# A change to a kernel

A Trainium2 kernel in Tile. Each change is traced through the code before it is run; then its result is given, and at the end why.

## The inputs

From the reference program:

~~~python
D_MODEL = 1024
BATCH = 1
SEQ = 1024
DEPTH = 2
DEC_BATCH = 1
DEC_SEQ = 32
PAST_LEN = 512
CHUNK = 64
N_A = DEPTH // 2
N_B = DEPTH - N_A
HG_HEADS = 8
HG_DK = D_MODEL // HG_HEADS
HG_DV = D_MODEL // HG_HEADS
GLA_BLOCK = 16
DA_HEADS = 8
DA_HEAD_DIM = D_MODEL // (2 * DA_HEADS)
Q_BLOCK = 128
NUM_BUCKETS = 32
MAX_DISTANCE = 256
D_FF = 2816
CONV_W = 3
PLE_DIM = 256
EPS = 1e-6
kernel_name = 'yoco_hgrn2_diffattn_streaming_step'
_drawn_inputs = setup_inputs
def setup_inputs(seed: int = 0) -> dict:
    key = jax.random.key(seed)
    ks = jax.random.split(key, 32)
    nrm = jax.random.normal
    f32 = jnp.float32
    d = {}
    d['x_prompt'] = nrm(ks[0], (BATCH, SEQ, D_MODEL), f32)
    d['x_sample'] = nrm(ks[1], (DEC_BATCH, DEC_SEQ, D_MODEL), f32)
    d['cache_k'] = nrm(ks[2], (DEC_BATCH, PAST_LEN, DA_HEADS, 2 * DA_HEAD_DIM), f32)
    d['cache_v'] = nrm(ks[3], (DEC_BATCH, PAST_LEN, DA_HEADS, 2 * DA_HEAD_DIM), f32)
    d['state_hgrn'] = 0.5 * nrm(ks[4], (N_A, DEC_BATCH, HG_HEADS, HG_DK, HG_DV), f32)
    d['state_conv'] = nrm(ks[5], (DEPTH, DEC_BATCH, CONV_W - 1, D_FF), f32)
    d['p_prompt'] = nrm(ks[6], (DEPTH, BATCH, SEQ, PLE_DIM), f32)
    d['p_sample'] = nrm(ks[7], (DEPTH, DEC_BATCH, DEC_SEQ, PLE_DIM), f32)
    sd = D_MODEL ** -0.5
    d['g_norms'] = 1.0 + 0.02 * nrm(ks[8], (DEPTH, 4, D_MODEL), f32)
    d['w_in_a'] = sd * nrm(ks[9], (N_A, D_MODEL, 4 * D_MODEL), f32)
    d['lb_raw'] = 0.5 * nrm(ks[10], (N_A, D_MODEL), f32)
    d['g_hg'] = 1.0 + 0.02 * nrm(ks[11], (N_A, D_MODEL), f32)
    d['w_out_a'] = sd * nrm(ks[12], (N_A, D_MODEL, D_MODEL), f32)
    d['g_kv'] = 1.0 + 0.02 * nrm(ks[13], (D_MODEL,), f32)
    d['w_kv'] = sd * nrm(ks[14], (D_MODEL, 2 * D_MODEL), f32)
    d['rel_bias'] = 0.2 * nrm(ks[15], (NUM_BUCKETS, DA_HEADS), f32)
    d['w_q_b'] = sd * nrm(ks[16], (N_B, D_MODEL, D_MODEL), f32)
    d['lam_b'] = 0.1 * nrm(ks[17], (N_B, 4, DA_HEAD_DIM), f32)
    d['g_subln'] = 1.0 + 0.02 * nrm(ks[18], (N_B, D_MODEL), f32)
    d['w_out_b'] = sd * nrm(ks[19], (N_B, D_MODEL, D_MODEL), f32)
    d['w_ffn_in'] = sd * nrm(ks[20], (DEPTH, D_MODEL, 2 * D_FF), f32)
    d['conv_w'] = (CONV_W ** -0.5) * nrm(ks[21], (DEPTH, CONV_W, D_FF), f32)
    d['conv_b'] = 0.01 * nrm(ks[22], (DEPTH, D_FF), f32)
    d['w_ffn_out'] = (D_FF ** -0.5) * nrm(ks[23], (DEPTH, D_FF, D_MODEL), f32)
    d['w_ple'] = (PLE_DIM ** -0.5) * nrm(ks[24], (DEPTH, PLE_DIM, D_MODEL), f32)
    d['w_ple_gate'] = sd * nrm(ks[25], (DEPTH, D_MODEL, D_MODEL), f32)
    return d
def setup_inputs(seed=0):
    import zlib
    import numpy as np
    out = dict(_drawn_inputs(seed))
    spreads = {}
    factors = {'g_hg': 2.773, 'g_kv': 2.721, 'lam_b': 3.009, 'g_subln': 5.621, 'conv_b': 6.932}
    for name, (base, spread) in spreads.items():
        noise = np.random.default_rng([zlib.crc32(name.encode()), seed]).standard_normal(out[name].shape)
        drawn = base * np.exp(spread * noise) if base else spread * noise
        out[name] = __import__('jax').numpy.asarray(drawn.astype(out[name].dtype))
    for name, factor in factors.items():
        out[name] = (out[name] * factor).astype(out[name].dtype)
    return out
~~~

## The kernel

This version passes the check below. Parts that the changes do not touch are left out, as marked.

~~~python
import math
from contextlib import ExitStack, contextmanager
import numpy as np
import concourse.bass as bass
import concourse.tile as tile
from concourse import mybir
from concourse._compat import with_exitstack
F32 = mybir.dt.float32
F32R = mybir.dt.float32r
I32 = mybir.dt.int32
AF = mybir.ActivationFunctionType
ALU = mybir.AluOpType
PSUM = bass.MemoryType.PSUM
DRAM = bass.MemoryType.DRAM
P = 128
D = 1024
KD = D // P
SEQ = 1024
DEC = 32
PAST = 512
T = SEQ + DEC
H = 8
DFF = 2816
NFF = DFF // P
PLE = 256
EPS = 1e-6
NB = T // 32
NCH = SEQ // P
GT = [(0, 384), (384, 384), (768, 288)]
NA = 5
PV, EB = 3, 4
PT = 2
PVA = 7
FRATE, GRATE, LAG = 1.6, 1.3, 3
HT = T // 2
YT = [(0, HT), (HT, GT[2][0] - HT), GT[2]]
OUT = [[2 * i, 2 * i + 1] for i in range(8)] + [[16, 17, 18], [19, 20, 21]]
NEG = -3.0e38
LAM_INIT = 0.8 - 0.6 * math.exp(-0.3 * 1)
MUL, ADD, SUB = ALU.mult, ALU.add, ALU.subtract
class Trunk:
    def __init__(self, ctx, tc, io):
        self.ctx, self.tc, self.nc, self.io = ctx, tc, tc.nc, io
        self.uid = 0
    def nm(self, s):
        self.uid += 1
        return f"{s}_{self.uid}"
    def sb(self, pool, shape, dt, tag):
        return pool.tile(shape, dt, tag=tag, name=self.nm(tag))
    def setup(self):
        nc, tc, ctx, io = self.nc, self.tc, self.ctx, self.io
        self.cp = ctx.enter_context(tc.tile_pool(name="cp", bufs=1))
        self.wp = ctx.enter_context(tc.tile_pool(name="wp", bufs=1))
        self.xp = None
        self.pd = ctx.enter_context(tc.tile_pool(name="pd", bufs=3, space=PSUM))
        self.dp = ctx.enter_context(tc.tile_pool(name="dp", bufs=1, space=DRAM))
        self.wbase = [(self.wp, f"w{i}") for i in range(6)]
        cp = self.cp
        self.ones = cp.tile([P, P], F32, name="ones")
        nc.gpsimd.memset(self.ones, 1.0)
        self.eps = cp.tile([P, 1], F32, name="eps")
        nc.gpsimd.memset(self.eps, EPS)
        self.ident = cp.tile([P, P], F32, name="ident")
        self.gc = cp.tile([P, 12, KD], F32, name="gc")
        nc.sync.dma_start(self.gc, io["gvec"])
        self.ffc = cp.tile([P, 2, NFF, 6], F32, name="ffc")
        self.co = [cp.tile([P, NFF, 4], F32, name=f"co{i}") for i in range(2)]
    def G(self, i):
        return self.gc[:, i, :]
    def right(self, name, bufs):
        return self.tc.alloc_tile_pool(name=self.nm(name), bufs=bufs, side="right", reuse_waits="tile")
    def raw(self):
        return self.wp.tile([P, 1152], F32, tag="raw", name=self.nm("raw"), bufs=2)
    def slab(self):
        pool, tag = self.wslots[self.wnext % len(self.wslots)]
        self.wnext += 1
        return pool.tile([P, 1024], F32R, tag=tag, name=self.nm("ws"), bufs=1)
    def piece(self, src, gain=None, kk=8, eng=None, parts=1):
        nc = self.nc
        raw = self.raw()[:, 0:1024]
        wh, wl = self.slab(), self.slab()
        c, kp = 1024 // parts, kk // parts
        for i in range(parts):
            w = slice(i * c, i * c + c)
            nc.sync.dma_start(raw[:, w], src[:, w])
            if gain is not None:
                r3 = raw[:, w].rearrange("p (k f) -> p k f", k=kp)
                g3 = gain[:, i * kp:i * kp + kp].unsqueeze(2).broadcast_to([P, kp, 1024 // kk])
                (eng or nc.gpsimd).tensor_tensor(r3, r3, g3, MUL)
            nc.scalar.copy(wh[:, w], raw[:, w])
            nc.vector.tensor_tensor(wl[:, w], raw[:, w], wh[:, w].bitcast(F32), SUB)
        return wh, wl
    def mm3(self, ps, terms, start=True, stop=True, more=False):
        mm = self.nc.tensor.matmul
        n = len(terms)
        for i, (wh, wl, xh, xl) in enumerate(terms):
            mm(ps, wh, xh, start=start and i == 0, stop=False, skip_group_check=more)
            mm(ps, wh, xl, start=False, stop=False, skip_group_check=more)
            mm(ps, wl, xh, start=False, stop=stop and i == n - 1, skip_group_check=more)
    def ln_exp(self):
        self.tc.keep_in_program_order(self.nc.scalar.preload_act_table_set("natural_log_exp_and_others"))
    def psd(self):
        return self.pd.tile([P, 512], F32, tag="d", name=self.nm("psd"))
    def psm(self, tag="m"):
        if tag == "o":
            self.half = 256 - self.half
            return self.po[:, self.half:self.half + 256]
        return self.pm.tile([P, 512], F32, tag=tag, name=self.nm("ps" + tag), bufs=self.pmb[tag])
    @contextmanager
    def phase(self, name, bufs, more_w, **psum):
        with self.tc.tile_pool(name=self.nm(name), bufs=bufs, reuse_waits="tile") as pool:
            with self.tc.tile_pool(name=self.nm("pm"), bufs=1, space=PSUM, reuse_waits="tile") as self.pm:
                self.pmb = psum
                self.wslots = self.wbase + [(pool, f"x{i}") for i in range(2 * more_w)]
                self.wnext = 0
                yield pool
    def unit(self, w, x, t, nk=KD, w0=0, ps=None):
        n = GT[t][1]
        ps = (ps or self.psd())[:, :n]
        wh, wl = w
        self.mm3(ps, [(wh[:, (w0 + k) * P:(w0 + k + 1) * P], wl[:, (w0 + k) * P:(w0 + k + 1) * P],
                       x[0][k][t][:, :n], x[1][k][t][:, :n]) for k in range(nk)])
        return ps
    def unit_g(self, w, x, t):
        n = GT[t][1]
        ps = self.psd()[:, :n]
        wh, wl = w
        for a in (0, 4):
            self.mm3(ps, [(wh[:, k * P:(k + 1) * P], wl[:, k * P:(k + 1) * P], x[0][k][t], x[1][k][t])
                          for k in range(a, a + 4)], a == 0, a == 4)
            yield
        return ps
    def split(self, src, hi, lo):
        self.nc.scalar.copy(hi, src)
        self.nc.vector.tensor_tensor(lo, src, hi.bitcast(F32), SUB)
    def xtile(self, t):
        return self.xp.tile([P, GT[t][1]], F32R, tag=f"x{t}", name=self.nm(f"x{t}"), bufs=16)
    def rstd(self, acc, out, d, tag="r"):
        nc = self.nc
        n = acc.shape[-1]
        ps = self.psm(tag)[:, :n]
        nc.tensor.matmul(ps, self.ones, acc, start=True, stop=True)
        nc.scalar.activation(out, ps, AF.Ln, bias=self.eps, scale=1.0 / d)
        nc.scalar.activation(out, out, AF.Exp, scale=-0.5)
    def rstd_ps(self, acc, d, tag="m"):
        nc = self.nc
        ps = self.psm(tag) if tag != "d" else self.psd()
        ps = ps[:, :acc.shape[-1]]
        nc.tensor.matmul(ps, self.ones, acc, start=True, stop=True)
        nc.scalar.activation(ps, ps, AF.Ln, bias=self.eps, scale=1.0 / d)
        nc.scalar.activation(ps, ps, AF.Exp, scale=-0.5)
        return ps
    def sumsq(self, acc, src, first, tmp_pool, eng=None, tag="sq", w=384):
        nc = self.nc
        n = src.shape[-1]
        if first:
            nc.scalar.activation(acc, src, AF.Square)
        else:
            sq = tmp_pool.tile([P, w], F32, tag=tag, name=self.nm("sq"), bufs=2)[:, :n]
            nc.scalar.activation(sq, src, AF.Square)
            (eng or nc.gpsimd).tensor_tensor(acc, acc, sq, ADD)
    def rcol(self, R, rc, tmp):
        for i in range(9):
            m = P if i < 8 else DEC
            self.nc.vector.tensor_tensor_reduce(tmp[:m, 0:m], R[:m, i * P:i * P + m], self.ident[:m, 0:m], 1.0, 0.0,
                                                MUL, ADD, rc[:m, i:i + 1])
    def store_x(self, t, k, y, acc, tmp_pool, new=False):
        if new:
            self.x[0][k][t] = self.xtile(t)
            self.x[1][k][t] = self.xtile(t)
        hi, lo = self.x[0][k][t], self.x[1][k][t]
        self.split(y, hi, lo)
        if acc is not None:
            self.sumsq(acc, y, k == 0, tmp_pool)
    def og_load(self, og, h0, nh, ts):
        w = sum(GT[t][1] for t in ts)
        t0 = GT[ts[0]][0]
        raw = self.raw()[:, 0:nh * w].rearrange("p (h n) -> p h n", h=nh)
        self.nc.sync.dma_start(raw, self.ogd[h0:h0 + nh, :, t0:t0 + w].rearrange("h p n -> p h n"))
        for t in ts:
            for i in range(nh):
                self.og_split(og, h0 + i, t, raw[:, i, GT[t][0] - t0:GT[t][0] - t0 + GT[t][1]])
    def og_split(self, og, h, t, src):
        og[0][h][t], og[1][h][t] = self.xtile(t), self.xtile(t)
        self.split(src, og[0][h][t], og[1][h][t])
    def half_unit(self, w, og, j, h0, t, stop=True):
        n = GT[t][1]
        ps = self.psd()[:, :n]
        wh, wl = w[j // 2]
        o = (j % 2) * 512
        self.mm3(ps, [(wh[:, o + i * P:o + i * P + P], wl[:, o + i * P:o + i * P + P],
                       og[0][h0 + i][t], og[1][h0 + i][t]) for i in range(4)], stop=stop)
        return ps
    def mixer_first(self, wsrc):
# ... lines 195 to 198 left out
        self.og_load(og, 3, 1, [0, 1, 2])
        w = [self.piece(wsrc[0, 0]), self.piece(wsrc[0, 1])]
        self.og_load(og, 0, 3, [1])
        w.append(self.piece(wsrc[0, 2]))
        self.og_load(og, 0, 3, [2])
        for t, j in [(t, j) for js in (range(0, 6), range(6, 8)) for t in range(3) for j in js]:
            if (t, j) == (2, 3):
                w.append(self.piece(wsrc[0, 3]))
            if True:
                ps = self.half_unit(w, og, j, 0, t)
                m[j][t] = self.xtile(t)
                nc.scalar.copy(m[j][t].bitcast(F32), ps)
                yield
        self.og, self.m = og, m
    def mixer_last(self, o):
        for t, (t0, n) in enumerate(GT):
            if t < 2:
                self.og_load(self.og, 4, 3, [t])
            self.og_split(self.og, 7, t, o[:, t0:t0 + n])
    def mixer_out(self, l, wsrc, gpost, resid, yp):
        nc, tc, io = self.nc, self.tc, self.io
        with tc.tile_pool(name=self.nm("mo"), bufs=1, reuse_waits="tile") as mp:
            acc = [mp.tile([P, n], F32, tag=f"acc{t}", name=self.nm("acc")) for t, (_, n) in enumerate(GT)]
            xacc = self.new_acc()
            w = [self.piece(wsrc[1, jp]) for jp in range(4)]
            self.og_load(self.og, 4, 3, [2])
            ple = self.ple_load(l, mp)
            y = [[None] * 3 for _ in range(KD)]
            for ks in ((4, 5, 6, 7), (0, 1, 2, 3)):
                for i in (1, 2):
                    for k in ks:
                        y[k][i] = yp.tile([P, YT[i][1]], F32, tag=f"y{k}{i}", name=self.nm("y"))
            for k in range(KD):
                y[k][0] = yp.tile([P, YT[0][1]], F32, tag=f"y{k}0", name=self.nm("y"))
            g_in = self.G(4 * l + 2)
            def unit(t, j):
                ps = self.half_unit(w, self.og, j, 4, t, t < 2)
                m = self.m[j][t].bitcast(F32)
                if t == 2:
                    nc.tensor.matmul(ps, self.ident, m, start=False, stop=True)
                    m = y[j][2]
                    nc.scalar.copy(m, ps)
                else:
                    nc.vector.tensor_tensor(m, ps, m, ADD)
                with tc.high_priority():
                    self.sumsq(acc[t], m, j == 0, mp)
            rm, rx = [None] * 3, [None] * 3
            def norm_m(t):
                self.ln_exp()
                rm[t] = self.rstd_ps(acc[t], D)
                t0, n = GT[t]
                for j in range(KD):
                    m = y[j][2] if t == 2 else self.m[j][t].bitcast(F32)
                    x0 = mp.tile([P, 384], F32, tag="x0", name=self.nm("x0"), bufs=4)[:, :n]
                    nc.sync.dma_start(x0, resid[j][:, t0:t0 + n])
                    nc.vector.scalar_tensor_tensor(m, m, gpost[:, j:j + 1], rm[t], MUL, MUL)
                    nc.vector.tensor_tensor(m, m, x0, ADD)
                    nc.sync.dma_start(self.xm[j][:, t0:t0 + n], m)
                    self.sumsq(xacc[t], m, j == 0, mp, tag="sqx")
            def norm_x(t):
                rx[t] = self.rstd_ps(xacc[t], D)
                t0, n = GT[t]
                for j in range(KD):
                    m = y[j][2] if t == 2 else self.m[j][t].bitcast(F32)
                    for i, (y0, ny) in enumerate(YT):
                        a, b = max(t0, y0), min(t0 + n, y0 + ny)
                        if a < b:
                            nc.vector.scalar_tensor_tensor(y[j][i][:, a - y0:b - y0], m[:, a - t0:b - t0],
                                                           g_in[:, j:j + 1], rx[t][:, a - t0:b - t0], MUL, MUL)
            with tc.manual_schedule(engines={mybir.EngineType.PE}):
                for t, j in [(t, j) for t in range(3) for j in range(KD)]:
                    unit(t, j)
# ... lines 271 to 276 left out
                for j in self.ple(mp, *ple):
                    if j == 0:
                        norm_m(2)
                    if j == 1:
                        norm_x(1)
                        self.xp.release()
                        out = self.operands(y)
                        next(out)
                    if j == 5:
                        with tc.high_priority():
                            norm_x(2)
        return out
    def ple_load(self, l, pool):
        io = self.io
        ple = []
        for k in range(2):
            raw = self.raw()[:, 0:T]
            self.nc.sync.dma_start(raw, io["pT"][l, k])
            ph, pl = [pool.tile([P, T], F32R, tag="ple", name=self.nm("ple"), bufs=4) for _ in range(2)]
            self.split(raw, ph, pl)
            ple.append((ph, pl))
        return ple, [self.piece(io["wple"][l, k]) for k in range(2)]
    def ple(self, pool, ple, wpl):
        nc = self.nc
        for j in range(KD):
            js = slice(j * P, (j + 1) * P)
            pe = pool.tile([P, T], F32, tag="pe", name=self.nm("pe"), bufs=2)
            for t, (t0, n) in enumerate(GT):
                ps = self.psd()[:, :n]
                self.mm3(ps, [(wpl[k][0][:, js], wpl[k][1][:, js],
                               ple[k][0][:, t0:t0 + n], ple[k][1][:, t0:t0 + n]) for k in range(2)])
                with self.tc.high_priority():
                    nc.scalar.copy(pe[:, t0:t0 + n], ps)
            nc.sync.dma_start(self.ped[j], pe)
            yield j
    def new_acc(self):
        return [self.np_.tile([P, n], F32, tag=f"xacc{t}", name=self.nm("xacc")) for t, (_, n) in enumerate(GT)]
    def layer_end(self, l, wsrc, gpost, resid, last):
        tc = self.tc
        with self.phase("ff", 1, 2, m=4, r=1) as fp:
            with tc.tile_pool(name=self.nm("yp"), bufs=1, reuse_waits="tile") as yp:
                self.p1 = fp.tile([P, HT], F32, tag="p1", name=self.nm("p1"))
                for i in range(4):
                    fp.tile([P, 1024], F32R, tag=f"x{i}", name=self.nm("ws"), bufs=1)
                b = self.mixer_out(l, wsrc, gpost, resid, yp)
                w = self.weights7(l, 0)
                b = next(b)
            with tc.tile_pool(name=self.nm("rp"), bufs=1, reuse_waits="tile") as rp:
                ready = self.ffn_in(l, w, b, fp, rp)
                self.opb.release()
                self.opa.release()
                self.xp = self.right("xp", 16)
                with tc.tile_pool(name=self.nm("fo"), bufs=1, reuse_waits="tile") as f2:
                    self.ffn_out(l, rp, f2, ready, last)
    def operands(self, y):
        nc = self.nc
        out = {}
        def alloc(op, ps):
            for p in ps:
                out[p] = [[op.tile([P, HT], F32R, tag=f"b{p}{k}{i}", name=self.nm(f"b{p}")) for i in range(2)]
                          for k in range(4)]
        cut = YT[1][1]
        parts = slice(0, cut), slice(cut, HT)
        def b(kh, hf, k, i):
            return y[4 * kh + k][1 + i] if hf else y[4 * kh + k][0][:, parts[i]]
        def put(p, kh, hf, i=None):
            for k in range(4):
                c = slice(0, HT) if i is None else parts[i]
                self.split(y[4 * kh + k][0] if i is None else b(kh, hf, k, i), *[o[:, c] for o in out[p][k]])
        def sums(i):
            put(3, 1, 1, i)
            for k in range(4):
                b11, b12, b22 = b(0, 0, k, i), b(0, 1, k, i), b(1, 1, k, i)
                nc.vector.tensor_tensor(b11, b12, b11, SUB)
                nc.vector.tensor_tensor(b12, b22, b12, SUB)
                nc.vector.tensor_tensor(b22, b22, b11, SUB)
            put(6, 1, 1, i)
        def sum4(i):
            for k in range(4):
                nc.vector.tensor_tensor(b(1, 0, k, i), b(1, 0, k, i), b(1, 1, k, i), SUB)
        self.opa = self.right("opa", 1)
        alloc(self.opa, (1, 3, 2, 6))
        put(1, 0, 0)
        put(2, 1, 0)
        sums(0)
        sum4(0)
        yield
        sums(1)
        self.opb = self.right("opb", 1)
        alloc(self.opb, (7, 5, 4))
        for i in range(2):
            put(7, 0, 1, i)
        put(5, 0, 0)
        sum4(1)
        put(4, 1, 0)
        yield out
    def weights7(self, l, ft):
        nc = self.nc
        rg, ru = self.raw(), self.raw()
        nc.sync.dma_start(rg[:, 0:1024], self.io["wfi"][l, ft])
        nc.sync.dma_start(ru[:, 0:1024], self.io["wfi"][l, NFF + ft])
        a11, a12, a21, a22 = rg[:, 0:512], rg[:, 512:1024], ru[:, 0:512], ru[:, 512:1024]
        out = {p: self.slab() for p in (1, 6, 2, 7, 5, 4, 3)}
        def put(p, src):
            self.split(src, out[p][:, 0:512], out[p][:, 512:1024])
        put(1, a11)
        put(4, a22)
        nc.vector.tensor_tensor(a22, a21, a22, ADD)
        nc.vector.tensor_tensor(a21, a11, a21, SUB)
        nc.vector.tensor_tensor(a11, a22, a11, SUB)
        put(6, a11)
        put(2, a12)
        put(7, a21)
        put(5, a22)
        nc.vector.tensor_tensor(a12, a12, a11, SUB)
        put(3, a12)
        return out
    def ffn_in(self, l, a, b, fp, rp):
        nc, tc = self.nc, self.tc
        pieces = [slice(0, HT // 2), slice(HT // 2, HT)]
        def row():
            return rp.tile([P, T + 4], F32, tag="y", name=self.nm("y"), bufs=8)
        for ft in range(NFF):
            a = self.weights7(l, ft) if ft else a
            cv = self.ffc[:, l, ft, :]
            def prod(p, ps, more=False):
                w = a[p]
                for s, n in enumerate(pieces):
                    self.mm3(ps[s], [(w[:, k * P:k * P + P], w[:, 512 + k * P:512 + k * P + P],
                                      b[p][k][0][:, n], b[p][k][1][:, n]) for k in range(4)], not more, True, more)
            def add(out, ps, other):
                with tc.high_priority():
                    nc.vector.tensor_tensor(out, ps, other, ADD)
            X = [self.psm()[:, 0:HT // 2] for _ in range(2)]
            prod(1, X)
            p1 = fp.tile([P, HT], F32, tag="p1", name=self.nm("p1"))
            gp = row()
            with tc.high_priority():
                for s, n in enumerate(pieces):
                    nc.scalar.copy(p1[:, n], X[s])
            nc.gpsimd.memset(gp[:, 0:2], 0.0)
            nc.gpsimd.tensor_copy(gp[:, 1026:1028], cv[:, 4:6])
            Y = [self.psm()[:, 0:HT // 2] for _ in range(2)]
            uu = row()
            u2, u3 = uu[:, 0:HT], uu[:, HT:T]
            for p in (2, 6) if ft == 0 else (6, 2):
                if p == 6:
                    prod(6, Y)
                    for s, n in enumerate(pieces):
                        add(u2[:, n], Y[s], p1[:, n])
                else:
                    prod(2, X, more=True)
                    with tc.high_priority():
                        for s, n in enumerate(pieces):
                            nc.scalar.copy(gp[:, 2 + n.start:2 + n.stop], X[s])
            prod(7, Y, more=True)
            for s, n in enumerate(pieces):
                add(u3[:, n], Y[s], p1[:, n])
            Z = [self.psd()[:, 0:HT // 2] for _ in range(2)]
            prod(5, Z)
            u = row()
            for s, n in enumerate(pieces):
                add(u[:, HT + n.start:HT + n.stop], Z[s], u3[:, n])
            prod(4, Y, more=True)
            for s, n in enumerate(pieces):
                add(u[:, n], Y[s], p1[:, n])
            prod(3, Z, more=True)
            if ft == NFF - 1:
                ready = self.out_operands(l, OUT[0], row, lambda: self.raw()[:, 0:T])
            n0, n1 = pieces
            e = SEQ - HT - n1.start
            add(gp[:, 2 + HT:2 + HT + n1.start], Z[0], u2[:, n0])
            add(gp[:, 2 + HT + n1.start:2 + SEQ], Z[1][:, 0:e], u2[:, n1.start:n1.start + e])
            add(gp[:, 4 + SEQ:4 + T], Z[1][:, e:], u2[:, n1.start + e:HT])
            nc.gpsimd.tensor_copy(self.co[l][:, ft, 0:2], gp[:, 1024:1026])
            nc.gpsimd.tensor_copy(self.co[l][:, ft, 2:4], gp[:, 1058:1060])
            c = row()[:, 0:T + 2]
            nc.scalar.activation(c, gp[:, 0:T + 2], AF.Identity, bias=cv[:, 3:4], scale=cv[:, 0:1])
            nc.vector.scalar_tensor_tensor(c, gp[:, 1:T + 3], cv[:, 1:2], c, MUL, ADD)
            nc.vector.scalar_tensor_tensor(c, gp[:, 2:T + 4], cv[:, 2:3], c, MUL, ADD)
            nc.scalar.activation(c, c, AF.Silu)
            nc.vector.tensor_tensor(u[:, 0:SEQ], u[:, 0:SEQ], c[:, 0:SEQ], MUL)
            nc.vector.tensor_tensor(u[:, SEQ:T], u[:, SEQ:T], c[:, SEQ + 2:], MUL)
            nc.sync.dma_start(self.hd[ft], u[:, 0:T])
        nc.sync.dma_start(self.io["conv"][l], self.co[l])
        return ready
    def out_operands(self, l, grp, row, raw):
        hs, wos = [], []
        for ft in grp:
            r = raw()
            self.nc.sync.dma_start(r, self.hd[ft])
            hs.append([row()[:, 0:T].bitcast(F32R) for _ in range(2)])
            self.split(r, *hs[-1])
            wos.append(self.piece(self.io["wfo"][l, ft]))
        return hs, wos
    def ffn_out(self, l, fp, f2, ready, last):
        nc, tc, io = self.nc, self.tc, self.io
# ... lines 474 to 478 left out
        def row():
            return fp.tile([P, T + 4], F32, tag="y", name=self.nm("y"), bufs=8)
        def post(t):
            self.ln_exp()
            r = self.rstd_ps(acc[t], D, "d")
            t0, n = GT[t]
            for j in range(KD):
                y = f[j][t]
                x0 = f2.tile([P, 384], F32, tag="x0", name=self.nm("x0"), bufs=2)[:, :n]
                nc.sync.dma_start(x0, self.xm[j][:, t0:t0 + n])
                nc.vector.scalar_tensor_tensor(y, y, g_post[:, j:j + 1], r, MUL, MUL)
                nc.vector.tensor_tensor(y, y, x0, ADD)
                self.store_x(t, j, y, None, f2, new=True)
        for gi, grp in enumerate(OUT):
            lastg = gi == len(OUT) - 1
            hs, wos = ready if gi == 0 else self.out_operands(l, grp, row, lambda: f2.tile(
                [P, T], F32, tag="rh", name=self.nm("rh"), bufs=2))
            def out_unit(j, t):
                t0, n = GT[t]
                ps = self.psm()[:, :n]
                js = slice(j * P, (j + 1) * P)
                self.mm3(ps, [(wo[0][:, js], wo[1][:, js], h[0][:, t0:t0 + n], h[1][:, t0:t0 + n])
                              for wo, h in zip(wos, hs)])
                if gi == 0:
                    f[j][t] = f2.tile([P, n], F32, tag=f"f{t}", name=self.nm("f"), bufs=8)
                    nc.scalar.copy(f[j][t], ps)
                else:
                    with tc.high_priority():
                        nc.vector.tensor_tensor(f[j][t], ps, f[j][t], ADD)
                if lastg:
                    with tc.high_priority():
                        self.sumsq(acc[t], f[j][t], j == 0, f2)
            if gi == 3 and not last:
# ... lines 512 to 519 left out
        def gate(w, j, t):
            t0, n = GT[t]
            ps = self.unit(w, self.x, t, ps=self.psm())
            sg = f2.tile([P, 384], F32, tag="sg", name=self.nm("sg"), bufs=2)[:, :n]
            nc.scalar.activation(sg, ps, AF.Sigmoid)
            nc.vector.tensor_tensor(sg, pe[j][:, t0:t0 + n], sg, MUL)
            nc.vector.tensor_tensor(f[j][t], sg, f[j][t], ADD)
            nc.sync.dma_start(dst[j][:, t0:t0 + n], f[j][t])
        def store(t):
            for j in range(KD):
                self.store_x(t, j, f[j][t], self.acc[t], f2)
        with tc.manual_schedule(engines={mybir.EngineType.PE}):
            for t, j in [(t, j) for t in range(3) for j in range(KD)]:
                out_unit(j, t)
                if t and j == 2:
                    post(t - 1)
            wg.update({j: self.piece(io["wpg"][l, j]) for j in range(NA)})
            for j in range(KD):
                pe.append(row()[:, 0:T])
                nc.sync.dma_start(pe[j], self.ped[j])
            for js in (range(0, NA), range(NA, KD)):
                wg.update({j: self.piece(io["wpg"][l, j]) for j in js if j not in wg})
                fin = js[-1] == KD - 1 and not last
                for t in range(3):
# ... lines 544 to 553 left out
    def load_x(self, gp):
        nc, io = self.nc, self.io
        ws = [self.piece(io["wia"][i], parts=PT) for i in (8, 0)]
        self.x = ([[None] * 3 for _ in range(KD)], [[None] * 3 for _ in range(KD)])
        self.acc = self.new_acc()
        raws = []
        for k in range(KD):
            raw = gp.tile([P, T], F32, tag="v", name=self.nm("xraw"))
            nc.sync.dma_start(raw, io["xT"][k])
            g = self.G(0)[:, k:k + 1]
            for t, (t0, n) in enumerate(GT):
                hi, lo = self.xtile(t), self.xtile(t)
                self.x[0][k][t], self.x[1][k][t] = hi, lo
                nc.scalar.activation(hi, raw[:, t0:t0 + n], AF.Identity, scale=g)
                nc.vector.scalar_tensor_tensor(lo, raw[:, t0:t0 + n], g, hi.bitcast(F32), MUL, SUB)
            raws.append(raw)
        pss = [[(self.psm() if i else self.psd())[:, :n] for _, n in GT] for i in range(2)]
        for k in range(KD):
            for i, (wh, wl) in enumerate(ws):
                for t in range(3):
                    self.mm3(pss[i][t], [(wh[:, k * P:k * P + P], wl[:, k * P:k * P + P],
                                          self.x[0][k][t], self.x[1][k][t])], k == 0, k == KD - 1)
        for k in range(KD):
            for t, (t0, n) in enumerate(GT):
                self.sumsq(self.acc[t], raws[k][:, t0:t0 + n], k == 0, gp, nc.vector, tag="kt", w=512)
        return pss
    def proj(self, pool, src, gain, R, tag="pv", bufs=5, pss=None):
        nc = self.nc
        w = None if pss else self.piece(src, gain)
        out = pool.tile([P, T], F32, tag=tag, name=self.nm("pr"), bufs=bufs)
        for t, (t0, n) in enumerate(GT):
            o = out[:, t0:t0 + n]
            if pss:
                nc.scalar.copy(o, pss[t])
                ps = o
            else:
# ... lines 590 to 592 left out
    def proj_nat(self, src, gain, evac):
        ws = [self.piece(src[i], gain[:, 4 * i:4 * i + 4], kk=4) for i in range(2)]
        for i in range(9):
            t, c = i // 3, i % 3
            m = P if i < 8 else DEC
            ps = self.psd()[:m, 0:256]
            terms = []
            for k in range(KD):
                wh, wl = (w[:, (k % 4) * 256:(k % 4) * 256 + 256] for w in ws[k // 4])
                xh, xl = (self.x[i_][k][t][:, c * P:c * P + m] for i_ in range(2))
                terms.append((xh, xl, wh, wl))
            self.mm3(ps, terms)
            evac(i, m, ps)
    def head_norm(self, pool, o, tag="v"):
        nc = self.nc
        sq = pool.tile([P, T], F32, tag=tag, name=self.nm("hsq"))
        nc.scalar.activation(sq, o, AF.Square)
        rh = pool.tile([P, T], F32, tag=tag, name=self.nm("rh"))
        for t, (t0, n) in enumerate(GT):
            self.rstd(sq[:, t0:t0 + n], rh[:, t0:t0 + n], P)
        return rh
    def hgrn(self):
        nc, tc, io = self.nc, self.tc, self.io
        with self.phase("hg", 8, 1, m=4, r=1) as gp:
            def V(s):
                return gp.tile([P, T], F32, tag="v", name=self.nm(s))
            def S1(shape, tag, bufs=1, dt=F32):
                return gp.tile(shape, dt, tag=tag, name=self.nm(tag), bufs=bufs)
            pss = self.load_x(gp)
            nc.sync.dma_start(self.ident, io["ident"])
            nc.sync.dma_start(self.ffc, io["ffc"])
            self.ln_exp()
            R = S1([P, T], "R")
            for t, (t0, n) in enumerate(GT):
                self.rstd(self.acc[t], R[:, t0:t0 + n], D)
            rm = S1([P, T], "rm", dt=mybir.dt.bfloat16)
            nc.gpsimd.memset(rm, 1.0)
            nc.gpsimd.memset(rm.rearrange("p (b l) -> p b l", l=32)[:, :, 0:1], 0.0)
            tri = S1([P, 32], "tri", dt=I32)
            nc.sync.dma_start(tri, io["tri"])
            A2 = [S1([P, T], f"A{i}") for i in range(2)]
            for a in A2:
                nc.gpsimd.memset(a, 0.0)
            lb = self.G(8)
            sm_ = S1([P, 3, KD], "lbt")
            e, s, oml = sm_[:, 0], sm_[:, 1], sm_[:, 2]
            nc.vector.tensor_tensor(e, lb, lb, SUB)
            nc.scalar.activation(e, e, AF.Exp)
            nc.vector.reciprocal(s, e)
            nc.vector.tensor_tensor(s, e, s, MUL)
            nc.vector.tensor_tensor(s, s, s, SUB)
            nc.vector.tensor_scalar(oml, s, -1.0, 1.0, MUL, ADD)
            lnoml = S1([P, KD], "lnoml")
            nc.scalar.activation(lnoml, oml, AF.Ln)
            fac, fs, qs, gs_, sgs, vts = {}, {}, {}, {}, {}, {}
            wia = io["wia"]
            def pv(tag):
                return gp.tile([P, T], F32, tag="pv", name=self.nm(tag), bufs=PVA)
            def silu(x):
                self.tc.keep_in_program_order(nc.scalar.activation(x, x, AF.Silu))
            def dense(tag):
                w = self.wq.pop(0)
                if self.wsrc:
                    self.wq.append(self.piece(self.wsrc.pop(0)))
                out = pv(tag)
                for t, (t0, n) in enumerate(GT):
                    ps = yield from self.unit_g(w, self.x, t)
                    nc.vector.tensor_tensor(out[:, t0:t0 + n], ps, R[:, t0:t0 + n], MUL)
                return out
            def first(tag, ps):
                out = pv(tag)
                for t, (t0, n) in enumerate(GT):
                    o = out[:, t0:t0 + n]
                    nc.scalar.copy(o, ps[t])
                    nc.vector.tensor_tensor(o, o, R[:, t0:t0 + n], MUL)
                return out
# ... lines 669 to 689 left out
            F = G = None
            fh = gh = 0
            wait, fdue, gdue = 0, 0.0, 0.0
            with tc.manual_schedule(engines={mybir.EngineType.PE}):
                go = True
                while go or gh < H:
                    go = next(dn, "end") != "end"
                    if F is None and fh < H and fh in fs and gh >= fh - 1:
                        F = self.gla_factors(V, S1, fh, fs[fh], qs, rm, oml, lnoml, fac)
# ... lines 699 to 738 left out
        def b3(x):
            return x.rearrange("p (b l) -> p b l", l=32)
# ... lines 741 to 784 left out
        def c4(x):
            return x[:, 0:SEQ].rearrange("p (c i l) -> p c i l", i=4, l=32)
# ... lines 787 to 797 left out
    def gla(self, gp, S1, V, h, fac, sgs, vts, A, tri):
        nc, io = self.nc, self.io
        kd, qd, kf, qe, lql, qi, kc, tot = fac
        mm = nc.tensor.matmul
# ... lines 802 to 831 left out
        ps = self.psm()
# ... lines 833 to 849 left out
        def v(c):
            return vn[:, c, :]
# ... lines 852 to 860 left out
        S = [None]
# ... lines 862 to 894 left out
        ps = self.psm()[:, 0:32]
# ... lines 896 to 915 left out
    def bias_table(self, pool):
        nc, io = self.nc, self.io
        rb = self.cp.tile([32, H], F32, name="rb")
        nc.sync.dma_start(rb, io["rel_bias"])
        for i in range(3):
            w = slice(i * 384, i * 384 + 384)
            oh, bt = (pool.tile([P, 384], F32, tag=tag, name=self.nm(tag), bufs=2) for tag in ("sg", "x0"))
# ... lines 923 to 928 left out
    def skew(self, h, off, rows, n):
        a = self.zd[h, 0, 0:n]
        return bass.AP(tensor=a.tensor, offset=a.offset + off, ap=[[1151, rows], [1, n]])
    def attn(self):
        nc, tc, io = self.nc, self.tc, self.io
        with self.phase("at", 5, 1, s=2, m=2, o=1) as ap:
            def S1(shape, tag, bufs=1, dt=F32):
                return ap.tile(shape, dt, tag=tag, name=self.nm(tag), bufs=bufs)
            self.po, self.half = self.pm.tile([P, 512], F32, tag="o", name="po", bufs=1), 0
            self.ln_exp()
            R = S1([P, T], "R")
# ... lines 940 to 961 left out
            for h in range(H):
# ... lines 963 to 965 left out
                q32 = ap.tile([P, T], F32, tag="pv", name=self.nm("q32"), bufs=PV)
# ... lines 967 to 971 left out
                    def evac(i, m, ps, vn=vn, hp=h // 2):
                        nc.scalar.activation(vn[:m, i, :], ps, AF.Identity, scale=rc[:m, i:i + 1])
                        nc.sync.dma_start(io["v"][i * P:i * P + m, hp * 256:hp * 256 + 256], vn[:m, i, :])
# ... lines 975 to 980 left out
    def attn_head(self, ap, S1, h, k32, q32, v, qbd, nlam, lrow, gs):
        nc, io = self.nc, self.io
        mm = nc.tensor.matmul
# ... lines 984 to 1000 left out
        o = ap.tile([P, T], F32, tag="v", name=self.nm("o"), bufs=1)
        def norm(po, t0, n):
            w = o[:, t0:t0 + n]
            nc.scalar.copy(w, po)
            sq = S1([P, 256], "hq", 2)[:, :n]
            nc.scalar.activation(sq, w, AF.Square)
            self.rstd(sq, sq, P, "o")
            nc.vector.scalar_tensor_tensor(w, w, gs[:, h:h + 1], sq, MUL, MUL)
# ... lines 1009 to 1038 left out
            def turn(b):
                ps = self.psm()
                nt = 4 if b < pr else 3
                for i in range(nt):
                    kt, a = 2 * b + i // 2, i % 2 if b < pr or i < 2 else 1
                    nc.tensor.transpose(ps[:, i * P:i * P + P], ws[a][:, kt * P:kt * P + P], self.ident)
                wts.append(S1([P, 512], "wt", 2)[:, 0:nt * P])
                nc.scalar.copy(wts[b], ps[:, 0:nt * P])
# ... lines 1047 to 1065 left out
        p1 = self.psm("s")
# ... lines 1067 to 1076 left out
        ps = self.psm()
# ... lines 1078 to 1094 left out
def build(tc, io, upto=99):
    with ExitStack() as ctx:
# ... lines 1097 to 1099 left out
        k.ogd = k.dp.tile([H, P, T], F32, name="ogd")
        k.ped = k.dp.tile([KD, P, T], F32, name="ped")
        k.xd = k.dp.tile([KD, P, T], F32, name="xd")
        k.xm = k.dp.tile([KD, P, T], F32, name="xm")
        k.hd = k.dp.tile([NFF, P, T], F32, name="hd")
        k.bd = k.dp.tile([H, 1152], F32, name="bd")
        k.zd = k.dp.tile([H, P, 1152], F32, name="zd")
# ... lines 1107 to 1114 left out
_IN = {"xT": (KD, P, T), "ident": (P, P), "gvec": (P, 12, KD), "ffc": (P, 2, NFF, 6), "tri": (P, 32),
# ... lines 1116 to 1120 left out
_OUT = {"yT": (KD, P, T), "kT": (H, P, T), "v": (T, D), "conv": (2, P, NFF, 4), "sp": (H, P, P), "ssm": (H, P, P)}
def onehot():
    rel = np.arange(-1023, 129)
    n = np.abs(rel)
    nf = np.maximum(n, 1).astype(np.float32)
    large = 8 + (np.log(nf / np.float32(8)) / np.float32(math.log(256 / 8)) * np.float32(8)).astype(np.int32)
    b = np.where(rel > 0, 16, 0) + np.where(n < 8, n, np.minimum(large, 15))
    return (np.arange(32)[:, None] == b[None, :]).astype(np.float32)
def pack(a):
# ... lines 1130 to 1132 left out
    def tiles(w):
        k, n = w.shape
        return c(w.reshape(k // P, P, n // P, P).transpose(2, 1, 0, 3)).reshape(n // P, P, k)
    def halves(w):
        return c(w.reshape(2, 4, P, 4, 2, P).transpose(0, 3, 2, 4, 1, 5)).reshape(2, 4, P, 1024)
    def nat(w):
        n = w.shape[1]
        return c(w.reshape(2, 4, P, n // 256, 256).transpose(3, 0, 2, 1, 4)).reshape(n // 256, 2, P, 1024)
    def col(v):
        return v.reshape(-1, P).T
# ... lines 1143 to 1150 left out
    r = {
        "xT": x.T.reshape(KD, P, T), "ident": np.eye(P, dtype=f), "gvec": np.stack(gvec, 1), "ffc": ffc,
        "tri": np.tile((j[:, None] <= j[None, :]).astype(np.int32), (4, 1)),
        "wia": np.concatenate([tiles(wia[:, 0:2048]), tiles(wia[:, 3072:4096]), tiles(wia[:, 2048:3072])], 0),
        "woa": halves(a["w_out_a"][0]),
        "wfi": np.stack([tiles(w) for w in a["w_ffn_in"]]),
# ... lines 1157 to 1165 left out
def kernel(**inputs):
# ... lines 1167 to 1170 left out
    io = {}
    for n, v in arrays.items():
        io[n] = nc.dram_tensor(n, v.shape, mybir.dt.from_np(v.dtype), kind="ExternalInput").ap()
    for n, s in _OUT.items():
        io[n] = nc.dram_tensor(n, s, F32, kind="ExternalOutput").ap()
# ... lines 1176 to 1187 left out
~~~

## The check

Each version is built for the chip and then run in the instruction-level simulator with its race detector on. The run must end, and the outputs must be finite and agree with the reference within bounds. A version can fail by a data race, a semaphore race, a deadlock, NaN or inf, wrong values, a read of memory that it has not written, or a refusal by the build. The simulator fills memory that was never written with NaN and refuses most reads of bytes that still belong to an earlier tile. Tile gives a tile its slot at its first write; tiles of one tag take their slots in the order in which the code first writes them, while other ready work may be reordered; a deadlock over slots is found when the kernel is built. The race detector takes semaphore waits and drains, with what follows from them, as order. Queue order serves between TensorE's matmuls and transposes, except in the row-tile case below; on another engine it does not order a compute instruction's write after an earlier compute instruction's read, whatever the distance. It also counts as data races, when nothing orders them, two engines on one PSUM bank and 32-partition quadrant, reads included; two matmuls from different row tiles of one tiling mode into one bank and quadrant; and two Pool instructions in which different Q7 cores both read or both write the same 16 partitions, the cores being counted from each operand's start partition. A wait on an engine's compute instruction covers its earlier compute instructions. Most reads of SBUF or PSUM bytes last written under another tensor's name are refused, padding included.

## Change 1, to the kernel above

~~~diff
--- before.py
+++ after.py
@@ -224,6 +224,7 @@
             self.og_load(self.og, 4, 3, [2])
             ple = self.ple_load(l, mp)
             y = [[None] * 3 for _ in range(KD)]
+            yp.tile([P, 8], F32, tag="pad", name=self.nm("pad"))
             for ks in ((4, 5, 6, 7), (0, 1, 2, 3)):
                 for i in (1, 2):
                     for k in ks:
@@ -238,9 +239,9 @@
                     nc.tensor.matmul(ps, self.ident, m, start=False, stop=True)
                     m = y[j][2]
                     nc.scalar.copy(m, ps)
-                else:
-                    nc.vector.tensor_tensor(m, ps, m, ADD)
                 with tc.high_priority():
+                    if t < 2:
+                        nc.vector.tensor_tensor(m, ps, m, ADD)
                     self.sumsq(acc[t], m, j == 0, mp)
             rm, rx = [None] * 3, [None] * 3
             def norm_m(t):
@@ -319,10 +320,12 @@
                 for i in range(4):
                     fp.tile([P, 1024], F32R, tag=f"x{i}", name=self.nm("ws"), bufs=1)
                 b = self.mixer_out(l, wsrc, gpost, resid, yp)
-                w = self.weights7(l, 0)
+                w = [self.piece(self.io["wfi"][l, i]) for i in (0, NFF)]
+                first = self.blocks(w, next(b))
+                w1 = self.weights7(l, 1)
                 b = next(b)
             with tc.tile_pool(name=self.nm("rp"), bufs=1, reuse_waits="tile") as rp:
-                ready = self.ffn_in(l, w, b, fp, rp)
+                ready = self.ffn_in(l, first, w1, b, fp, rp)
                 self.opb.release()
                 self.opa.release()
                 self.xp = self.right("xp", 16)
@@ -333,8 +336,8 @@
         out = {}
         def alloc(op, ps):
             for p in ps:
-                out[p] = [[op.tile([P, HT], F32R, tag=f"b{p}{k}{i}", name=self.nm(f"b{p}")) for i in range(2)]
-                          for k in range(4)]
+                out[p] = [[op.tile([P, HT], F32R, tag=f"b{p}{k}{i}", name=self.nm(f"b{p}"), bufs=1)
+                           for i in range(2)] for k in range(4)]
         cut = YT[1][1]
         parts = slice(0, cut), slice(cut, HT)
         def b(kh, hf, k, i):
@@ -343,31 +346,34 @@
             for k in range(4):
                 c = slice(0, HT) if i is None else parts[i]
                 self.split(y[4 * kh + k][0] if i is None else b(kh, hf, k, i), *[o[:, c] for o in out[p][k]])
-        def sums(i):
-            put(3, 1, 1, i)
-            for k in range(4):
-                b11, b12, b22 = b(0, 0, k, i), b(0, 1, k, i), b(1, 1, k, i)
-                nc.vector.tensor_tensor(b11, b12, b11, SUB)
-                nc.vector.tensor_tensor(b12, b22, b12, SUB)
-                nc.vector.tensor_tensor(b22, b22, b11, SUB)
-            put(6, 1, 1, i)
-        def sum4(i):
-            for k in range(4):
-                nc.vector.tensor_tensor(b(1, 0, k, i), b(1, 0, k, i), b(1, 1, k, i), SUB)
+        def sub(o, p, q):
+            for i in range(2):
+                for k in range(4):
+                    nc.vector.tensor_tensor(b(*o, k, i), b(*p, k, i), b(*q, k, i), SUB)
         self.opa = self.right("opa", 1)
         alloc(self.opa, (1, 3, 2, 6))
-        put(1, 0, 0)
-        put(2, 1, 0)
-        sums(0)
-        sum4(0)
-        yield
-        sums(1)
+        with self.tc.high_priority():
+            put(1, 0, 0)
+            put(2, 1, 0)
+        put(3, 1, 1, 0)
+        yield
         self.opb = self.right("opb", 1)
         alloc(self.opb, (7, 5, 4))
+        direct = dict(out)
+        for i in range(2):
+            put(4, 0, 1, i)
+        put(3, 1, 1, 1)
+        sub((0, 0), (0, 1), (0, 0))
+        sub((0, 1), (1, 1), (0, 1))
+        sub((1, 1), (1, 1), (0, 0))
+        for i in range(2):
+            put(6, 1, 1, i)
+        sub((1, 0), (1, 0), (1, 1))
+        yield direct
         for i in range(2):
             put(7, 0, 1, i)
         put(5, 0, 0)
-        sum4(1)
+        alloc(self.opb, (4,))
         put(4, 1, 0)
         yield out
     def weights7(self, l, ft):
@@ -391,13 +397,32 @@
         nc.vector.tensor_tensor(a12, a12, a11, SUB)
         put(3, a12)
         return out
-    def ffn_in(self, l, a, b, fp, rp):
+    def blocks(self, w, b):
+        out = []
+        for hf, wi, mk in ((0, 0, "mm"), (0, 1, "mm"), (1, 0, "dd"), (1, 1, "dr")):
+            out.append([(self.psd() if m == "d" else self.psm(m))[:, 0:HT // 2] for m in mk])
+            for s in range(2):
+                n = slice(s * HT // 2, (s + 1) * HT // 2)
+                self.mm3(out[-1][s], [(w[wi][0][:, k * P:(k + 1) * P], w[wi][1][:, k * P:(k + 1) * P],
+                                       b[p][k % 4][0][:, n], b[p][k % 4][1][:, n])
+                                      for k in range(KD) for p in [((1, 2), (4, 3))[hf][k // 4]]])
+        return out
+    def ffn_in(self, l, first, a, b, fp, rp):
         nc, tc = self.nc, self.tc
         pieces = [slice(0, HT // 2), slice(HT // 2, HT)]
+        n0, n1 = pieces
+        e = SEQ - HT - n1.start
         def row():
             return rp.tile([P, T + 4], F32, tag="y", name=self.nm("y"), bufs=8)
+        def copies(pairs):
+            with tc.high_priority():
+                for out, ps in pairs:
+                    nc.scalar.copy(out, ps)
+        def halo(gp, cv):
+            nc.gpsimd.memset(gp[:, 0:2], 0.0)
+            nc.gpsimd.tensor_copy(gp[:, 1026:1028], cv[:, 4:6])
         for ft in range(NFF):
-            a = self.weights7(l, ft) if ft else a
+            a = self.weights7(l, ft) if ft > 1 else a
             cv = self.ffc[:, l, ft, :]
             def prod(p, ps, more=False):
                 w = a[p]
@@ -407,47 +432,48 @@
             def add(out, ps, other):
                 with tc.high_priority():
                     nc.vector.tensor_tensor(out, ps, other, ADD)
-            X = [self.psm()[:, 0:HT // 2] for _ in range(2)]
-            prod(1, X)
-            p1 = fp.tile([P, HT], F32, tag="p1", name=self.nm("p1"))
-            gp = row()
-            with tc.high_priority():
+            if ft:
+                X = [self.psm()[:, 0:HT // 2] for _ in range(2)]
+                prod(1, X)
+                p1 = fp.tile([P, HT], F32, tag="p1", name=self.nm("p1"))
+                gp = row()
+                copies([(p1[:, n], X[s]) for s, n in enumerate(pieces)])
+                halo(gp, cv)
+                Y = [self.psm()[:, 0:HT // 2] for _ in range(2)]
+                uu = row()
+                u2, u3 = uu[:, 0:HT], uu[:, HT:T]
+                prod(6, Y)
                 for s, n in enumerate(pieces):
-                    nc.scalar.copy(p1[:, n], X[s])
-            nc.gpsimd.memset(gp[:, 0:2], 0.0)
-            nc.gpsimd.tensor_copy(gp[:, 1026:1028], cv[:, 4:6])
-            Y = [self.psm()[:, 0:HT // 2] for _ in range(2)]
-            uu = row()
-            u2, u3 = uu[:, 0:HT], uu[:, HT:T]
-            for p in (2, 6) if ft == 0 else (6, 2):
-                if p == 6:
-                    prod(6, Y)
-                    for s, n in enumerate(pieces):
-                        add(u2[:, n], Y[s], p1[:, n])
-                else:
-                    prod(2, X, more=True)
-                    with tc.high_priority():
-                        for s, n in enumerate(pieces):
-                            nc.scalar.copy(gp[:, 2 + n.start:2 + n.stop], X[s])
-            prod(7, Y, more=True)
-            for s, n in enumerate(pieces):
-                add(u3[:, n], Y[s], p1[:, n])
-            Z = [self.psd()[:, 0:HT // 2] for _ in range(2)]
-            prod(5, Z)
-            u = row()
-            for s, n in enumerate(pieces):
-                add(u[:, HT + n.start:HT + n.stop], Z[s], u3[:, n])
-            prod(4, Y, more=True)
-            for s, n in enumerate(pieces):
-                add(u[:, n], Y[s], p1[:, n])
-            prod(3, Z, more=True)
+                    add(u2[:, n], Y[s], p1[:, n])
+                prod(2, X, more=True)
+                copies([(gp[:, 2 + n.start:2 + n.stop], X[s]) for s, n in enumerate(pieces)])
+                prod(7, Y, more=True)
+                for s, n in enumerate(pieces):
+                    add(u3[:, n], Y[s], p1[:, n])
+                Z = [self.psd()[:, 0:HT // 2] for _ in range(2)]
+                prod(5, Z)
+                u = row()
+                for s, n in enumerate(pieces):
+                    add(u[:, HT + n.start:HT + n.stop], Z[s], u3[:, n])
+                prod(4, Y, more=True)
+                for s, n in enumerate(pieces):
+                    add(u[:, n], Y[s], p1[:, n])
+                prod(3, Z, more=True)
+            else:
+                gp, u = row(), row()
+                halo(gp, cv)
+                X, Y, Z, W = first
+                copies([(gp[:, 2 + n.start:2 + n.stop], X[s]) for s, n in enumerate(pieces)])
+                copies([(u[:, n], Y[s]) for s, n in enumerate(pieces)])
+                copies([(gp[:, 2 + HT:2 + HT + n1.start], Z[0]), (gp[:, 2 + HT + n1.start:2 + SEQ], Z[1][:, 0:e]),
+                        (gp[:, 4 + SEQ:4 + T], Z[1][:, e:])])
+                copies([(u[:, HT + n.start:HT + n.stop], W[s]) for s, n in enumerate(pieces)])
             if ft == NFF - 1:
                 ready = self.out_operands(l, OUT[0], row, lambda: self.raw()[:, 0:T])
-            n0, n1 = pieces
-            e = SEQ - HT - n1.start
-            add(gp[:, 2 + HT:2 + HT + n1.start], Z[0], u2[:, n0])
-            add(gp[:, 2 + HT + n1.start:2 + SEQ], Z[1][:, 0:e], u2[:, n1.start:n1.start + e])
-            add(gp[:, 4 + SEQ:4 + T], Z[1][:, e:], u2[:, n1.start + e:HT])
+            if ft:
+                add(gp[:, 2 + HT:2 + HT + n1.start], Z[0], u2[:, n0])
+                add(gp[:, 2 + HT + n1.start:2 + SEQ], Z[1][:, 0:e], u2[:, n1.start:n1.start + e])
+                add(gp[:, 4 + SEQ:4 + T], Z[1][:, e:], u2[:, n1.start + e:HT])
             nc.gpsimd.tensor_copy(self.co[l][:, ft, 0:2], gp[:, 1024:1026])
             nc.gpsimd.tensor_copy(self.co[l][:, ft, 2:4], gp[:, 1058:1060])
             c = row()[:, 0:T + 2]
~~~

### Trace

1. Hunks in order.
- H1: an unwritten tile `pad` [P, 8] in pool `yp`.
- H2: the `t < 2` add in `unit` moves under `high_priority`; operands are unchanged.
- H3: `layer_end` loads two `piece`s (`wfi[l,0]`, `wfi[l,NFF]`), calls `blocks`, then `weights7(l, 1)`; tags `raw`, w0-w5, x0-x3.
- H4: `alloc` gains `bufs=1`.
- H5: `operands` is reordered, has three yields, takes the snapshot `direct`, and allocates tags `b4**` twice in `opb`.
- H6: new `blocks` with eight PSUM tiles, tags "m", "d", "r".
- H7: `ffn_in` at ft=0 copies from `first`; ft=1 uses `w1`.

2. Generator. `mixer_out` calls `next(out)` at j==1, which runs to the bare `yield`. `next(b)` then returns `direct`, and the last `next(b)` returns `out`. Three yields meet three calls. `y[k][2]` is normalised in `norm_x(2)` at j==5. Before the first yield only `y[k][0]` and `b(1,1,k,0)=y[4+k][1]` are read, and `norm_x(1)` has written both: `y[k][0]` covers tokens 0..528 and `y[k][1]` covers 528..768. `norm_x(0)` is in lines 271-276, which are left out.

3. Contents of `direct`. `cut = 768-528 = 240`.
- `direct[1]` is B11 (k 0-3, tokens 0..528) and `direct[2]` is B21.
- `direct[4]` is `put(4,0,1,i)`, which is B12: columns 0:240 from `y[k][1]`, 240:528 from `y[k][2]` (288 wide).
- `direct[3]` is B22, part 0 before the yield and part 1 after it.

In `blocks`, hf=0 takes p=1 for k<4 and p=2 for k≥4; hf=1 takes 4 then 3, with weight columns `k*P`. So X=gate/first half, Y=up/first half, Z=gate/second half, W=up/second half. `alloc` binds a new list to `out[4]`, so the shallow copy `direct` keeps the old tiles, whose B12 was split before any `sub`.

4. The Strassen operands. The old order per part was b11=b12-b11, b12=b22-b12, b22=b22-b11, put 6, b21=b21-b22. The new `sub` calls are `(0,0)=(0,1)-(0,0)`, `(0,1)=(1,1)-(0,1)`, `(1,1)=(1,1)-(0,0)`, put 6, `(1,0)=(1,0)-(1,1)`. The formulas are identical, and puts 1, 2, 3 precede them in program order, so products 1-7 receive the same values.

5. The ft=0 copies. `e = 1024-528-264 = 232`. The written ranges of `gp` are 0:2, 2:530, 530:794, 794:1026, 1026:1028 and 1028:1060 (`Z[1][:, 232:264]`, 32 wide), so all of T+4=1060 is filled. `u` is written over 0:528 and 528:1056. ScalarE reads PSUM and writes fp32 SBUF, a legal pair, and each matmul output of 264 columns lies inside one bank.

6. PSUM count. `blocks` uses "mm","mm","dd","dr": 4 m, 3 d, 1 r, against `m=4, r=1` and `pd bufs=3`. All eight banks are live until the ft=0 copies. Does anything between `blocks` and those copies need a bank? `weights7(l,1)` and the operand splits use none. Earlier d and r tiles (`ple`'s `psd`, `rstd_ps` with tag "m") are released by readers that need nothing from `blocks`. Each tile's first matmul has `start=True` in its own bank, so the written-bits of one group cannot be cleared by another.

7. What the copies wait on. Their destinations are `row()` tiles in pool `rp`, which opens after `yp` closes, and may reuse the bytes of `yp`. With `reuse_waits="tile"` a row waits on the release of the `y` tiles below it. The last readers of `y` are `put(7..)`, `put(5..)`, `put(4,1,0)` and, for `y[4+k][1]` and `y[4+k][2]`, the last `sub`. The new `b4` tiles (`bufs=1`) need the old `b4` tiles released, which happens after the Z and W matmuls of `blocks`. Those matmuls need PSUM slots that are free by step 6, and no row. The chain runs blocks, `put(4,1,0)`, release of `y`, rows, copies, and it never turns back.

8. Weight slabs. There are ten slots, w0-w5 and x0-x3, and `wnext` starts at 0.
- `mixer_out`: four pieces take slots 0-7; the `wple` pieces take 8, 9, 0, 1. `wnext=12`.
- The new pieces take slots 2, 3, 4, 5.
- `weights7(l,1)` takes 6, 7, 8, 9, 0, 1, 2 for p = 1, 6, 2, 7, 5, 4, 3.

Slot 2 (p=3) needs the gate `wh` released, which follows the Z matmuls of `blocks`. That `put(3, a12)` is traced before the last `next(b)`, but it waits only on TensorE work whose inputs (`direct`, `w`) were traced earlier. At ft=2 the slots are 3-9: slots 3-5 are freed by `blocks`, 6-9 by ft=1's products 1, 6, 2, 7. At ft=21 the seven slabs plus `out_operands`' four make eleven requests for ten slots. The eleventh falls on p=1's slot, which `prod(1, X)` has already finished with, so no request waits on a later instruction. `raw` (bufs=2) is freed after each split.

9. First-write order within a tag. PSUM "m": blocks' four tiles, then X, Y at ft=1, which wait for the ft=0 copies, as step 7 allows. Row tag "y" (bufs=8): ft=0 takes gp, u, c; ft=1 takes gp, uu, u, c, seven in total. `gp` at ft=0 is first written by `halo`, `u` by a copy, in allocation order. `p1`: `self.p1` is never written in the printed lines, and the first written `p1` is now ft=1's, whose writer precedes its readers.

10. `xp.release()` and `opb`. `opb` is opened at the same point in the trace as before, after `mixer_out` returns, while `mp` is closed. `direct[4]` lives in it and is written before `blocks` reads it. The second allocation reuses the same eight tags, so `opb` stays at 3×8×2112 bytes. Growth is `pad` alone, 32 bytes; it is never written and never read. The full SBUF sum cannot be formed because pools are left out.

11. Does `pad` shift `y` so that a stale byte is read? Every `y`, row and operand column read in steps 2-5 has a writer under its own name beforehand, so placement changes only which release a tile waits on.

12. H2. `m = ps + m` precedes `sumsq(acc[t], m, ...)` in trace order, so the read-after-write edge stays. For t==2, `m` is rebound to `y[j][2]` and the add is skipped, as in the original branch. The in-place `sub` ops on VectorE follow reads by ScalarE and VectorE splits of the same `y` tiles; these are tracked tile accesses outside any critical section, so Tile places the waits. Both inputs start at partition 0, so the quadrant hang does not arise.

13. Manual schedule. `blocks` is traced outside `manual_schedule`, after the `ple` matmuls, so the fixed TensorE order inside it is unaltered. The removed ft=0 Strassen block carried no explicit waits.

14. Weighing. No certain fault appears: values agree (steps 3-5), and the slots form no cycle (steps 6-9). The remaining risks, in order, are a slot deadlock with all eight banks held, then SBUF space. The riskiest new access is `put(4, 1, 0)` into the re-allocated `b4` tiles. It is closed by `blocks` being traced before `b = next(b)` and by its Z and W tiles needing only "dd" and "dr". The forecast is a pass.

Verdict before the run: it passes the check (chance of passing: 72 in 100).

### Result

The version passed the check.

## Why change 1 passed

A near version deadlocked:

~~~text
DeadlockException: Deadlock detected!
Tile psm_1035_6778 (needed by I-6780, InstMatmult from kernel.py::97) is waiting for a slot of tag 'm' of pool 'pm_747' (bufs=4); all of that tag's slots are held by psm_1029_6621, psm_1030_6622, psm_1031_6623, psm_1032_6624.
Tile b4_1018_6597 (needed by I-6605, InstTensorCopy from kernel.py::134) is waiting for a slot of tag 'b400' of pool 'opb_984' (bufs=1); all of that tag's slots are held by b4_1001_6464.
Tile b4_1020_6599 (needed by I-6607, InstTensorCopy from kernel.py::134) is waiting for a slot of tag 'b410' of pool 'opb_984' (bufs=1); all of that tag's slots are held by b4_1003_6466.
[cut]
~~~

From that version to this one (the hunks that bear on the fault; one other is left out):

~~~diff
--- before.py
+++ after.py
@@ -322,9 +322,9 @@
                 b = self.mixer_out(l, wsrc, gpost, resid, yp)
                 w = [self.piece(self.io["wfi"][l, i]) for i in (0, NFF)]
-                direct = next(b)
+                first = self.blocks(w, next(b))
                 w1 = self.weights7(l, 1)
                 b = next(b)
             with tc.tile_pool(name=self.nm("rp"), bufs=1, reuse_waits="tile") as rp:
-                ready = self.ffn_in(l, w, direct, w1, b, fp, rp)
+                ready = self.ffn_in(l, first, w1, b, fp, rp)
                 self.opb.release()
                 self.opa.release()
@@ -398,5 +398,15 @@
         put(3, a12)
         return out
-    def ffn_in(self, l, w0, direct, a, b, fp, rp):
+    def blocks(self, w, b):
+        out = []
+        for hf, wi, mk in ((0, 0, "mm"), (0, 1, "mm"), (1, 0, "dd"), (1, 1, "dr")):
+            out.append([(self.psd() if m == "d" else self.psm(m))[:, 0:HT // 2] for m in mk])
+            for s in range(2):
+                n = slice(s * HT // 2, (s + 1) * HT // 2)
+                self.mm3(out[-1][s], [(w[wi][0][:, k * P:(k + 1) * P], w[wi][1][:, k * P:(k + 1) * P],
+                                       b[p][k % 4][0][:, n], b[p][k % 4][1][:, n])
+                                      for k in range(KD) for p in [((1, 2), (4, 3))[hf][k // 4]]])
+        return out
+    def ffn_in(self, l, first, a, b, fp, rp):
         nc, tc = self.nc, self.tc
         pieces = [slice(0, HT // 2), slice(HT // 2, HT)]
@@ -458,15 +463,10 @@
                 gp, u = row(), row()
                 halo(gp, cv)
-                X, Y, Z = ([mk()[:, 0:HT // 2] for _ in range(2)] for mk in (self.psm, self.psm, self.psd))
-                block(w0[0], (1, 2), X)
-                block(w0[1], (1, 2), Y)
+                X, Y, Z, W = first
                 copies([(gp[:, 2 + n.start:2 + n.stop], X[s]) for s, n in enumerate(pieces)])
                 copies([(u[:, n], Y[s]) for s, n in enumerate(pieces)])
-                block(w0[0], (4, 3), Z)
                 copies([(gp[:, 2 + HT:2 + HT + n1.start], Z[0]), (gp[:, 2 + HT + n1.start:2 + SEQ], Z[1][:, 0:e]),
                         (gp[:, 4 + SEQ:4 + T], Z[1][:, e:])])
-                X = [self.psm()[:, 0:HT // 2] for _ in range(2)]
-                block(w0[1], (4, 3), X)
-                copies([(u[:, HT + n.start:HT + n.stop], X[s]) for s, n in enumerate(pieces)])
+                copies([(u[:, HT + n.start:HT + n.stop], W[s]) for s, n in enumerate(pieces)])
             if ft == NFF - 1:
                 ready = self.out_operands(l, OUT[0], row, lambda: self.raw()[:, 0:T])
~~~

The weak spot is the second `alloc(self.opb, (4,))` with `bufs=1`. `put(4, 1, 0)` gets its slots only after every matmul reading `direct[4]` has finished. The rule comes from the code and the message: those matmuls must need no slot whose release depends on `put(4, 1, 0)`.

In the near version, `X = [self.psm()[:, 0:HT // 2] for _ in range(2)]` before `block(w0[1], (4, 3), X)` asked for a fifth tile of tag "m", which has `bufs=4`. The message shows `psm_1035_6778` waiting behind four holders, likely the first X and Y, and `b4_1018_6597` waiting on `b4_1001_6464`. The message is cut, so the closing link is likely this: the copies out of X and Y write `row()` tiles in `rp`, these wait for the `y` bytes of `yp`, and `put(4, 1, 0)` is still to read `y`.

`alloc(self.opb, (4,))` also stands in the passing version. The tuple in `blocks` protects it: "mm", "mm", "dd", "dr" is 4 + 3 + 1 = 8 tiles against `m=4`, `bufs=3` on `pd` and `r=1`, the eight banks that the Trainium skill's "PSUM — Partial Sum Buffer" gives a partition. All four products finish without any evacuation, so the old `b4` tiles are released. Whether moving `blocks` before the last `next(b)` is needed in addition: not run.

On a chip. No chip run of this version is shown, and a pass in the simulator leaves that open.

The trace in hindsight. Steps 6 and 7 decided it: eight tiles fit eight slots, so the matmuls on `direct[4]` wait on no row.

Step 2, "`norm_x(1)` has written both", overstates: it writes tokens 384..768, so only 384..528 of `y[k][0]`; 0..384 needs `norm_x(0)`, whose call is not printed. Step 6, "Earlier d and r tiles": the tiles it names carry tags d and m. Step 10, "at the same point in the trace as before", is loose: `opb` still opens after `mixer_out` returns, but now before the part-1 split and subtractions, where `sums(1)` used to come first.

Steps 2 and 8 (`wnext=12`) rested on left-out `mixer_out` lines, and step 7 on a guess that `rp` reuses `yp`'s bytes. The pass settles the slot and SBUF space doubts of steps 10 and 14. Step 14's credit to trace order is not run separately.

To carry over. When a change allocates a `bufs=1` tag a second time while matmuls still read the first tile, count the PSUM tiles those matmuls need per tag against `bufs`. For any tile over the count, the release of the slot it waits for must not depend on the second allocation.
